# Post-norm residual update on the vector engine: gate products moved ahead of the RMS statistic, with renumbered semaphore counts

A Trainium2 kernel in raw Bass, reviewed for correctness before it was run.

## The reference

~~~python
import jax, jax.numpy as jnp
from jax import lax
import numpy as np
D_MODEL = 1024
BATCH = 1
SEQ = 512
DEPTH = 2
GRID_W = 64
CTX_LEN = 256
N_EVEN = (DEPTH + 1) // 2
N_ODD = DEPTH // 2
HEAD_DIM = 64
BLK = 128
POOL_WINDOWS = (2, 4, 8, 16)
POOL_GROUPS = 4
POOL_CH = D_MODEL // 2
POOL_GC = POOL_CH // POOL_GROUPS
B_HEADS = (D_MODEL // 2) // HEAD_DIM
B_KV = B_HEADS // 4
WINDOW = 128
AB_IN = POOL_CH + (B_HEADS + 2 * B_KV) * HEAD_DIM
C_HEADS = D_MODEL // HEAD_DIM
C_KV = C_HEADS // 4
C_IN = (C_HEADS + 2 * C_KV) * HEAD_DIM
D_FF = (8 * D_MODEL // 3) // 128 * 128
ROPE_BASE = 10000.0
EPS = 1e-6
NEG = -1e30
kernel_name = "hybrid_pool_window_global_convffn_dit"
def rms_norm(x, g):
    xf = x.astype(jnp.float32)
    y = xf * lax.rsqrt(jnp.mean(xf * xf, axis=-1, keepdims=True) + EPS)
    return (y * g.astype(jnp.float32)).astype(x.dtype)
def rope_tables(T):
    rows = T // GRID_W
    row = jnp.repeat(jnp.arange(rows), GRID_W).astype(jnp.float32)
    col = jnp.tile(jnp.arange(GRID_W), rows).astype(jnp.float32)
    n_freq = HEAD_DIM // 4
    freqs = ROPE_BASE ** (-jnp.arange(n_freq, dtype=jnp.float32) / n_freq)
    ang = jnp.concatenate([row[:, None] * freqs, col[:, None] * freqs], axis=-1)
    return jnp.cos(ang), jnp.sin(ang)
def apply_rope(x, cos, sin):
    half = HEAD_DIM // 2
    T = x.shape[1]
    shp = (1, T) + (1,) * (x.ndim - 3) + (half,)
    c, s = cos.reshape(shp), sin.reshape(shp)
    xf = x.astype(jnp.float32)
    x1, x2 = xf[..., :half], xf[..., half:]
    return jnp.concatenate([x1 * c - x2 * s, x2 * c + x1 * s], axis=-1).astype(x.dtype)
def attend(q, k, v, mask=None, sink=None):
    s = jnp.einsum('bqhgd,bkhd->bhgqk', q, k).astype(jnp.float32) * (HEAD_DIM ** -0.5)
    if mask is not None:
        s = jnp.where(mask, s, NEG)
    m = jnp.max(s, axis=-1, keepdims=True)
    if sink is not None:
        sk = sink.astype(jnp.float32)[None, :, :, None, None]
        m = jnp.maximum(m, sk)
    e = jnp.exp(s - m)
    den = jnp.sum(e, axis=-1, keepdims=True)
    if sink is not None:
        den = den + jnp.exp(sk - m)
    p = (e / den).astype(v.dtype)
    return jnp.einsum('bhgqk,bkhd->bqhgd', p, v)
def windowed_latent_attention(q, k, v, kc, vc, sink):
    B, T = q.shape[:2]
    nb = T // BLK
    pad = ((0, 0), (BLK, BLK), (0, 0), (0, 0))
    kp, vp = jnp.pad(k, pad), jnp.pad(v, pad)
    qi = jnp.arange(BLK)[:, None]
    ki = jnp.arange(3 * BLK)[None, :]
    ctx_ok = jnp.ones((BLK, kc.shape[1]), dtype=bool)
    def block(n):
        start = n * BLK
        qb = lax.dynamic_slice_in_dim(q, start, BLK, axis=1)
        kb = jnp.concatenate([lax.dynamic_slice_in_dim(kp, start, 3 * BLK, axis=1), kc], axis=1)
        vb = jnp.concatenate([lax.dynamic_slice_in_dim(vp, start, 3 * BLK, axis=1), vc], axis=1)
        qpos = start + qi
        kpos = start - BLK + ki
        band = (jnp.abs(qpos - kpos) <= WINDOW) & (kpos >= 0) & (kpos < T)
        mask = jnp.concatenate([band, ctx_ok], axis=1)
        return attend(qb, kb, vb, mask, sink)
    out = lax.map(block, jnp.arange(nb))
    return jnp.moveaxis(out, 0, 1).reshape(B, T, -1)
def global_latent_attention(q, k_all, v_all):
    B, T = q.shape[:2]
    nb = T // BLK
    def block(n):
        qb = lax.dynamic_slice_in_dim(q, n * BLK, BLK, axis=1)
        return attend(qb, k_all, v_all)
    out = lax.map(block, jnp.arange(nb))
    return jnp.moveaxis(out, 0, 1).reshape(B, T, -1)
def pool_mix(u, w, scale):
    B, T = u.shape[:2]
    uf = u.astype(jnp.float32)
    cs = jnp.concatenate([jnp.zeros_like(uf[:, :1]), jnp.cumsum(uf, axis=1)], axis=1)
    t = jnp.arange(T)
    means = []
    for g, win in enumerate(POOL_WINDOWS):
        lo = jnp.clip(t - win // 2, 0, T)
        hi = jnp.clip(t + win // 2, 0, T)
        cnt = (hi - lo).astype(jnp.float32)[None, :, None]
        means.append((cs[:, hi, g] - cs[:, lo, g]) / cnt)
    pooled = jnp.stack(means, axis=2)
    d = (pooled - uf).astype(u.dtype)
    y = jnp.einsum('btgc,gce->btge', d, w).reshape(B, T, POOL_CH)
    return y * scale
def split_ab(p):
    B, T = p.shape[:2]
    o = POOL_CH
    u = p[..., :o].reshape(B, T, POOL_GROUPS, POOL_GC)
    q = p[..., o:o + B_HEADS * HEAD_DIM].reshape(B, T, B_KV, B_HEADS // B_KV, HEAD_DIM)
    o += B_HEADS * HEAD_DIM
    k = p[..., o:o + B_KV * HEAD_DIM].reshape(B, T, B_KV, HEAD_DIM)
    o += B_KV * HEAD_DIM
    v = p[..., o:o + B_KV * HEAD_DIM].reshape(B, T, B_KV, HEAD_DIM)
    return u, q, k, v
def mixer_ab(h, hc, w_in, w_out, pool_w, pool_scale, sink, cos, sin, need_ctx):
    u, q, k, v = split_ab(h @ w_in)
    uc, qc, kc, vc = split_ab(hc @ w_in)
    q, k = apply_rope(q, cos, sin), apply_rope(k, cos, sin)
    a = windowed_latent_attention(q, k, v, kc, vc, sink)
    y = jnp.concatenate([pool_mix(u, pool_w, pool_scale), a], axis=-1) @ w_out
    yc = None
    if need_ctx:
        B, L = hc.shape[:2]
        ac = attend(qc, kc, vc, None, sink).reshape(B, L, -1)
        yc = jnp.concatenate([pool_mix(uc, pool_w, pool_scale), ac], axis=-1) @ w_out
    return y, yc
def split_c(p, q_g, k_g):
    B, T = p.shape[:2]
    o = C_HEADS * HEAD_DIM
    q = p[..., :o].reshape(B, T, C_KV, C_HEADS // C_KV, HEAD_DIM)
    k = p[..., o:o + C_KV * HEAD_DIM].reshape(B, T, C_KV, HEAD_DIM)
    o += C_KV * HEAD_DIM
    v = p[..., o:o + C_KV * HEAD_DIM].reshape(B, T, C_KV, HEAD_DIM)
    return rms_norm(q, q_g), rms_norm(k, k_g), v
def mixer_c(h, hc, w_qkv, w_out, q_g, k_g, cos, sin, need_ctx):
    q, k, v = split_c(h @ w_qkv, q_g, k_g)
    qc, kc, vc = split_c(hc @ w_qkv, q_g, k_g)
    q, k = apply_rope(q, cos, sin), apply_rope(k, cos, sin)
    k_all = jnp.concatenate([k, kc], axis=1)
    v_all = jnp.concatenate([v, vc], axis=1)
    y = global_latent_attention(q, k_all, v_all) @ w_out
    yc = None
    if need_ctx:
        B, L = hc.shape[:2]
        yc = attend(qc, kc, vc).reshape(B, L, -1) @ w_out
    return y, yc
def conv_ffn(h, w_up, conv_w, conv_b, w_down):
    u = h @ w_up
    up = jnp.pad(u, ((0, 0), (1, 1), (0, 0)))
    u = up[:, :-2] * conv_w[0] + up[:, 1:-1] * conv_w[1] + up[:, 2:] * conv_w[2] + conv_b
    a, b = jnp.split(u, 2, axis=-1)
    return (jax.nn.gelu(a) * b) @ w_down
def ada_params(cvec, w, b):
    return jnp.split(jax.nn.silu(cvec) @ w + b, 6, axis=-1)
def pre_mod(x, g, shift, scale):
    return rms_norm(x, g) * (1 + scale) + shift
def post_add(x, y, g, gate):
    return x + gate * rms_norm(y, g)
def setup_inputs(seed: int = 0) -> dict:
    key = jax.random.key(seed)
    ks = jax.random.split(key, 24)
    f32 = jnp.float32
    D = D_MODEL
    def nrm(k, shape, s):
        return jax.random.normal(k, shape, f32) * s
    return {
        "x": nrm(ks[0], (BATCH, SEQ, D), 1.0),
        "c": nrm(ks[1], (BATCH, D), 1.0),
        "ctx": nrm(ks[2], (BATCH, CTX_LEN, D), 1.0),
        "c_ctx": nrm(ks[3], (D,), 1.0),
        "ada_w": nrm(ks[4], (DEPTH, D, 6 * D), 0.5 * D ** -0.5),
        "ada_b": nrm(ks[5], (DEPTH, 6 * D), 0.02),
        "mix_pre_g": 1.0 + nrm(ks[6], (DEPTH, D), 0.02),
        "mix_post_g": 1.0 + nrm(ks[7], (DEPTH, D), 0.02),
        "ffn_pre_g": 1.0 + nrm(ks[8], (DEPTH, D), 0.02),
        "ffn_post_g": 1.0 + nrm(ks[9], (DEPTH, D), 0.02),
        "ab_w_in": nrm(ks[10], (N_EVEN, D, AB_IN), D ** -0.5),
        "ab_w_out": nrm(ks[11], (N_EVEN, POOL_CH + B_HEADS * HEAD_DIM, D), D ** -0.5),
        "pool_w": nrm(ks[12], (N_EVEN, POOL_GROUPS, POOL_GC, POOL_GC), POOL_GC ** -0.5),
        "pool_scale": 1.0 + nrm(ks[13], (N_EVEN, POOL_CH), 0.1),
        "sink_logit": nrm(ks[14], (N_EVEN, B_KV, B_HEADS // B_KV), 0.5),
        "c_w_qkv": nrm(ks[15], (N_ODD, D, C_IN), D ** -0.5),
        "c_w_out": nrm(ks[16], (N_ODD, C_HEADS * HEAD_DIM, D), D ** -0.5),
        "c_q_g": 1.0 + nrm(ks[17], (N_ODD, HEAD_DIM), 0.02),
        "c_k_g": 1.0 + nrm(ks[18], (N_ODD, HEAD_DIM), 0.02),
        "ffn_w_up": nrm(ks[19], (DEPTH, D, 2 * D_FF), D ** -0.5),
        "ffn_conv_w": nrm(ks[20], (DEPTH, 3, 2 * D_FF), 3 ** -0.5),
        "ffn_conv_b": nrm(ks[21], (DEPTH, 2 * D_FF), 0.02),
        "ffn_w_down": nrm(ks[22], (DEPTH, D_FF, D), D_FF ** -0.5),
    }
def reference(x, c, ctx, c_ctx, ada_w, ada_b, mix_pre_g, mix_post_g, ffn_pre_g, ffn_post_g,
              ab_w_in, ab_w_out, pool_w, pool_scale, sink_logit,
              c_w_qkv, c_w_out, c_q_g, c_k_g,
              ffn_w_up, ffn_conv_w, ffn_conv_b, ffn_w_down):
    T = x.shape[1]
    cos, sin = rope_tables(T)
    xc = ctx
    for l in range(DEPTH):
        need_ctx = l < DEPTH - 1
        sh1, sc1, g1, sh2, sc2, g2 = [m[:, None, :] for m in ada_params(c, ada_w[l], ada_b[l])]
        csh1, csc1, cg1, csh2, csc2, cg2 = ada_params(c_ctx, ada_w[l], ada_b[l])
        h = pre_mod(x, mix_pre_g[l], sh1, sc1)
        hc = pre_mod(xc, mix_pre_g[l], csh1, csc1)
        i = l // 2
        if l % 2 == 0:
            y, yc = mixer_ab(h, hc, ab_w_in[i], ab_w_out[i], pool_w[i], pool_scale[i], sink_logit[i],
                             cos, sin, need_ctx)
        else:
            y, yc = mixer_c(h, hc, c_w_qkv[i], c_w_out[i], c_q_g[i], c_k_g[i], cos, sin, need_ctx)
        x = post_add(x, y, mix_post_g[l], g1)
        f = conv_ffn(pre_mod(x, ffn_pre_g[l], sh2, sc2), ffn_w_up[l], ffn_conv_w[l], ffn_conv_b[l], ffn_w_down[l])
        x = post_add(x, f, ffn_post_g[l], g2)
        if need_ctx:
            xc = post_add(xc, yc, mix_post_g[l], cg1)
            fc = conv_ffn(pre_mod(xc, ffn_pre_g[l], csh2, csc2), ffn_w_up[l], ffn_conv_w[l], ffn_conv_b[l], ffn_w_down[l])
            xc = post_add(xc, fc, ffn_post_g[l], cg2)
    return x
_drawn_inputs = setup_inputs
def setup_inputs(seed=0):
    import zlib
    import numpy as np
    out = dict(_drawn_inputs(seed))
    spreads = {}
    factors = {'mix_pre_g': 7.853,
     'mix_post_g': 6.608,
     'ffn_pre_g': 5.258,
     'ffn_post_g': 7.096,
     'sink_logit': 8.0,
     'c_q_g': 8.0,
     'c_k_g': 8.0,
     'ffn_conv_b': 5.403}
    for name, (base, spread) in spreads.items():
        noise = np.random.default_rng([zlib.crc32(name.encode()), seed]).standard_normal(out[name].shape)
        drawn = base * np.exp(spread * noise) if base else spread * noise
        out[name] = __import__('jax').numpy.asarray(drawn.astype(out[name].dtype))
    for name, factor in factors.items():
        out[name] = (out[name] * factor).astype(out[name].dtype)
    return out
~~~

## The kernel before

This version passed the check below.

Parts that the change does not touch are left out, as marked.

~~~python
from contextlib import ExitStack
import concourse.bass as bass
from concourse import mybir
F32 = mybir.dt.float32
F32R = mybir.dt.float32r
BF16 = mybir.dt.bfloat16
ALU = mybir.AluOpType
ACT = mybir.ActivationFunctionType
AX_X = mybir.AxisListType.X
P = 128
BANK = 512
D = 1024
KC = D // P
SEQ, CTX = 512, 256
LAT_T, CTX_T = SEQ // P, CTX // P
ALL_T = LAT_T + CTX_T
TOK = SEQ + CTX
HD = 64
GROUP = 4
POOL_CH = D // 2
POOL_WINDOWS = (2, 4, 8, 16)
PAD = max(POOL_WINDOWS) // 2
UBUF = SEQ + CTX + 4 * PAD
B_HEADS, B_KV = 8, 2
C_HEADS, C_KV = 16, 4
DFF = (8 * D // 3) // 128 * 128
FT = DFF // P
EPS = 1e-6
SCALE = HD ** -0.5
STREAMS = ((0, SEQ), (SEQ, CTX))
PADDED = ((PAD, SEQ), (SEQ + 3 * PAD, CTX))
RAW = 3
UNITS = {"proj0": 12, "out0": 8, "up0": 2 * FT, "down0": 2 * FT,
         "proj1": 12, "out1": 8, "up1": 2 * FT, "down1": 2 * FT}
RINGS = {"proj": 4, "out": 4, "up": 3, "down": 3}
FIRST_UNIT = {}
# ... lines 37 to 40 left out
VEC_ROWS = 52
CONV_ROWS = 3 * 2 * FT
BIAS_ROWS = 2 * 2 * FT
PROJ = {
# ... lines 45 to 58 left out
INTERLEAVE = ("S0", "S1", "C", "E0", "C", "E1", "D0", "S2", "C", "D1", "E2", "C", "S3", "D2", "C", "E3", "C", "D3")
# ... lines 60 to 90 left out
def hybrid_backbone_kernel(nc, x_in, c, ctx_in, c_ctx, ada_w, ada_b, mix_pre_g, mix_post_g, ffn_pre_g,
# ... lines 92 to 95 left out
    with es:
        cursor = [(nc.sbuf_base + 63) // 64 * 64]
        def sb(name, shape, dt=F32, at=None):
            size = 2 if dt == BF16 else 4
            for s in shape[1:]:
# ... lines 101 to 220 left out
        ps = es.enter_context(nc.psum_tensor("ps", [P, 8, BANK], F32))
# ... lines 222 to 224 left out
        def sem(name):
            return es.enter_context(nc.semaphore(name))
# ... lines 227 to 302 left out
        def x_sync(sp):
            sp.dma_start(x[:, 0:LAT_T, :], x_in[0].rearrange("(t p) n -> p t n", p=P)).then_inc(x_landed, 16)
            sp.dma_start(x[:, LAT_T:ALL_T, :], ctx_in[0].rearrange("(t p) n -> p t n", p=P)).then_inc(ctx_landed, 16)
        def setup_tensor(pe):
            pe.wait_ge(rows_landed, 16 * 6)
# ... lines 308 to 312 left out
        SETUP_DVE = 5
        def setup_vector(dve):
# ... lines 315 to 322 left out
            dve.wait_ge(s("exp_c"), 1)
            nc.vector.tensor_scalar(silu[:, 1, :], silu[:, 0, :], 1.0, None, ALU.add).then_inc(s("setup_dve"), 1)
            dve.wait_ge(s("setup_dve"), 7)
            nc.vector.reciprocal(silu[:, 0, :], silu[:, 1, :]).then_inc(s("setup_dve"), 1)
            dve.wait_ge(s("setup_dve"), 8)
            nc.vector.tensor_tensor(cstat[:, :, 2:4].rearrange("p k v -> p v k"),
                                    cols[:, 32:48].rearrange("p (v k) -> p v k", v=2),
                                    silu[:, 0, :].rearrange("p (v k) -> p v k", v=2), ALU.mult).then_inc(s("setup_dve"), 1)
            for n in range(2):
                dve.wait_ge(s("rows_turned"), 2 + n)
# ... lines 333 to 341 left out
        ADA_RING = 4
        START_MACS = 8
        START_RING = 4
# ... lines 345 to 401 left out
        def ada_bias(dve, mem, n, rows_landed_, r0, nr, src):
            dve.wait_ge(s("ada_rows_landed"), 16 * rows_landed_)
            nc.vector.tensor_tensor(gate_rows[r0:r0 + nr, :], src, mem[2][r0:r0 + nr, :],
                                    ALU.add).then_inc(s("ada_biased"), 1)
        def ada_columns(dve, n, l, blocks, b):
            dve.wait_ge(s("ada_turned"), n)
# ... lines 408 to 432 left out
        def start_vector(dve):
# ... lines 434 to 439 left out
            dve.wait_ge(s("ada_sum"), 2)
            ada_bias(dve, (None, None, start_bias), 1, 2, 0, 4, psf[0:4, 4 * BANK:6 * BANK])
            dve.wait_ge(late_landed, 5 * 16)
            nc.vector.tensor_copy(ident_b[:, :], ident[:, :]).then_inc(s("late_dve"), 1)
            nc.vector.tensor_copy(mask_b[:, :, :], mask_f[:, :, :]).then_inc(s("late_dve"), 1)
            nc.vector.tensor_scalar(nsink[:, :], nsink[:, :], -1.0, None, ALU.mult).then_inc(s("late_dve"), 1)
            ada_columns(dve, 1, 0, (0, 1), 4)
            nc.vector.tensor_copy(pw_hi[:, :, :], pw[:, :, :]).then_inc(s("late_dve"), 1)
# ... lines 448 to 470 left out
            ada_turn(pe, 1, 4)
            close(pe, "pe")
        def start_scalar(act):
            for t in range(ALL_T):
                act.wait_ge(x_landed if t < LAT_T else ctx_landed, 16)
                if t:
                    act.wait_ge(s("mix0_xn"), t)
                nc.scalar.activation(xn[:, t, :], x[:, t, :], ACT.Square,
                                     accum_out=xsum[:, t:t + 1]).then_inc(s("mix0_sq"), 1)
                act.wait_ge(s("mix0_rms"), 2 * t + 2)
                nc.scalar.activation(xn[:, t, :], x[:, t, :], ACT.Copy,
                                     scale=xrms[:, t:t + 1]).then_inc(s("mix0_xn"), 1)
            close(act, "act")
        def start_pool(pool):
            pool.wait_ge(s("setup_dve"), SETUP_DVE)
            for t in range(ALL_T):
                x_rms(pool, "mix0", t)
            close(pool, "pool")
        def x_square(act, tag, after, t):
            act.wait_ge(s(f"{after}_post"), 4 * t + 4)
            nc.scalar.activation(xn[:, t, :], x[:, t, :], ACT.Square, accum_out=xsum[:, t:t + 1]).then_inc(s(f"{tag}_sq"), 1)
        def x_rms(pool, tag, t):
            pool.wait_ge(s(f"{tag}_sq"), t + 1)
            nc.gpsimd.tensor_scalar(xsum[:, t:t + 1], xsum[:, t:t + 1], 1.0 / D, EPS, ALU.mult,
                                    ALU.add).then_inc(s(f"{tag}_rms"), 1)
            pool.wait_ge(s(f"{tag}_rms"), 2 * t + 1)
            nc.gpsimd.tensor_tensor(xrms[:, t:t + 1], xsum[:, t:t + 1], minus_half[:, 0:1],
                                    ALU.pow).then_inc(s(f"{tag}_rms"), 1)
        def x_normed(dve, tag, t):
            dve.wait_ge(s(f"{tag}_rms"), 2 * t + 2)
            nc.vector.tensor_scalar(xn[:, t, :], x[:, t, :], xrms[:, t:t + 1], None, ALU.mult).then_inc(s(f"{tag}_xn"), 1)
        def norm_scalar(act, tag, before, sub, nt, b0, prefetch):
            after_phase(act, before)
            ns = 2 if nt == ALL_T else 1
            prefetch(act, range(0, 1))
            for k in range(KC):
                act.wait_ge(s(f"{tag}_turned"), k + 1)
                if k >= 2:
# ... lines 509 to 521 left out
        def norm_vector(dve, tag, before, nt):
            after_phase(dve, before)
            ns = 2 if nt == ALL_T else 1
            T = nt * P
# ... lines 526 to 550 left out
        def token_tiles(l):
            out = []
            for gi, (kind, _, w, nt, h0) in enumerate(PROJ[l]):
                if kind != "pool":
                    heads = w // HD if kind == "q" else w // HD // 2
# ... lines 556 to 581 left out
        U_BANK = (6, 0, 2, 6)
        ACC_BANK = (0, 6)
# ... lines 584 to 757 left out
        DIFFERENCE_AFTER = (0, 2, 7, 9)
        def window_sums(pool, windows):
            for f in windows:
                pool.wait_ge(s("u_read"), 2 * f + 2)
                src, reach = ubuf[:, f, :], 1
                for step in range(f + 1):
# ... lines 764 to 770 left out
                    if step:
                        pool.wait_ge(s("win_sum"), f * (f + 1) // 2 + step)
                    elif f:
                        pool.wait_ge(s("pool_d32"), 3 * f)
                    nc.gpsimd.tensor_tensor(dst[:, lo:hi], a, b, ALU.add).then_inc(s("win_sum"), 1)
                    src = dst
                    reach += max(1, 2 ** step)
        def proj_pool(pool, l, before):
# ... lines 779 to 783 left out
            for gi, (kind, _, width, nt, _) in enumerate(PROJ[l]):
# ... lines 785 to 790 left out
                elif l:
                    for t in range(nt):
# ... lines 793 to 798 left out
                        nc.gpsimd.tensor_scalar(qk_ms[:, 0:heads], qk_ss[:, 0:heads], 1.0 / HD, EPS, ALU.mult,
                                                ALU.add).then_inc(s("qk_rms"), 1)
                        pool.wait_ge(s("qk_rms"), 2 * n + 1)
                        nc.gpsimd.tensor_tensor(qk_r[:, 0:heads], qk_ms[:, 0:heads], minus_half[:, 0:heads],
# ... lines 803 to 811 left out
        def proj_vector(dve, l, before):
# ... lines 813 to 817 left out
            if l:
                dve.wait_ge(s("gain_landed"), 2 * 16)
                nc.vector.tensor_scalar(qk_gain[:, 0, :], qk_gain[:, 0, :], SCALE, None, ALU.mult).then_inc(s("qk_tab"), 1)
                dve.wait_ge(s("qk_tab"), 1)
                for i in range(4):
                    nc.vector.tensor_tensor(qk_tab[:, i, :, :], rope[:, i % 2, :, :],
                                            qk_gain[:, i // 2, :].unsqueeze(1).broadcast_to([P, ALL_T, HD]),
                                            ALU.mult).then_inc(s("qk_tab"), 1)
                dve.wait_ge(s("qk_tab"), 5)
            else:
                ada_macs(dve, beside_proj, (2, 3))
            for n, (gi, kind, t, heads, h0) in enumerate(tiles):
                W = heads * HD
# ... lines 831 to 841 left out
                if l:
# ... lines 843 to 847 left out
                    nc.vector.tensor_tensor(nrm, src, qk_r[:, 0:heads].unsqueeze(2).broadcast_to([P, heads, HD]),
                                            ALU.mult).then_inc(steps, 1)
                    at += 2
                    dve.wait_ge(steps, at)
# ... lines 852 to 857 left out
                for dst, tb_ in zip((a, b), tab):
                    nc.vector.tensor_tensor(dst, src, tb_.unsqueeze(1).broadcast_to([P, heads, HD]),
                                            ALU.mult).then_inc(steps, 1)
                at += 2
                dve.wait_ge(steps, at)
# ... lines 863 to 865 left out
                nc.vector.tensor_tensor(a[:, :, half:HD], a[:, :, half:HD], b[:, :, 0:half],
                                        ALU.add).then_inc(steps, 1)
                at += 2
                dve.wait_ge(steps, at)
# ... lines 870 to 902 left out
        def pool_difference(dve, f):
            acc = sums[:, f % 2, :]
            dve.wait_ge(s("win_sum"), (f + 1) * (f + 2) // 2)
            for v, (p0, w) in enumerate(PADDED):
                e = acc[:, p0:p0 + w]
                ends = e.rearrange("p (a n) -> p a n", n=PAD)[:, 0:w // PAD:w // PAD - 1, :]
                nc.vector.tensor_tensor(ends, ends, edge[:, f, :, :], ALU.mult).then_inc(s("pool_d32"), 1)
            dve.wait_ge(s("pool_d32"), 3 * f + 2)
            lo = PADDED[0][0]
            nc.vector.scalar_tensor_tensor(out=ubuf[:, f, lo:UBUF - PAD], in0=acc[:, lo:UBUF - PAD],
                                           scalar=1.0 / POOL_WINDOWS[f], in1=ubuf[:, f, lo:UBUF - PAD],
                                           op0=ALU.mult, op1=ALU.subtract).then_inc(s("pool_d32"), 1)
        def pool_lo(dve, f):
            dve.wait_ge(s("pool_hi"), 2 * f + 2)
            for c0, w in STREAMS:
                nc.vector.scalar_tensor_tensor(out=hT_lo[:, f, c0:c0 + w], in0=bank(4 + 2 * (f % 2), 1024)[:, c0:c0 + w],
                                               scalar=cols[:, 48 + f:49 + f], in1=hT_hi[:, f, c0:c0 + w].bitcast(F32),
                                               op0=ALU.mult, op1=ALU.subtract).then_inc(s("pool_out"), 2)
        def attn_setup(l):
            groups = attention_groups(l)
# ... lines 923 to 972 left out
        def attn_scalar(act, l, before):
# ... lines 974 to 976 left out
            for kind, g, i in steps:
                j, n, keys, masks = groups[g]
                h = 4 * g + i
                if kind == "E":
                    act.wait_ge(s(f"smax{l}"), h + 1)
                    W = len(keys) * P
# ... lines 983 to 1003 left out
        def attn_vector(dve, l, before):
# ... lines 1005 to 1008 left out
            def denominator(h):
                dve.wait_ge(s(f"exp_done{l}"), nden * h + nden)
                d = den
                if l == 0:
                    nc.vector.tensor_tensor(rden[:, h:h + 1], den[:, h:h + 1], esink[:, h:h + 1],
                                            ALU.add).then_inc(s(f"rden{l}"), 1)
                    dve.wait_ge(s(f"rden{l}"), 2 * h + 1)
                    d = rden
                nc.vector.reciprocal(rden[:, h:h + 1], d[:, h:h + 1]).then_inc(s(f"rden{l}"), 1)
            for kind, g, i in steps:
                j, n, keys, masks = groups[g]
                h = 4 * g + i
                if kind == "S":
                    dve.wait_ge(s(f"scores{l}"), h + 1)
                    sc = bank(2 * (h % 2), 1024)[:, 0:len(keys) * P]
                    if l == 0:
                        nc.vector.reduce_max(mx[:, h:h + 1], sc, AX_X).then_inc(s("smax_raw"), 1)
                        dve.wait_ge(s("smax_raw"), h + 1)
                        nc.vector.scalar_tensor_tensor(out=negm[:, h:h + 1], in0=mx[:, h:h + 1], scalar=-SCALE,
                                                       in1=nsink[:, GROUP * j + i:GROUP * j + i + 1],
                                                       op0=ALU.mult, op1=ALU.min).then_inc(s("smax0"), 1)
                    else:
                        nc.vector.tensor_reduce(negm[:, h:h + 1], sc, AX_X, ALU.max, negate=True).then_inc(s("smax1"), 1)
# ... lines 1032 to 1038 left out
                elif kind == "O":
                    dve.wait_ge(s(f"o_read{l}"), 2 * g + 2)
                    cc = slice(c_first + 2 * j, c_first + 2 * j + 2)
                    tt = slice(n * P, (n + 1) * P)
                    nc.vector.tensor_copy(hT_hi[:, cc, tt], o_tmp[:, g % 2, :, :]).then_inc(s(f"o_split{l}"), 1)
                    dve.wait_ge(s(f"o_split{l}"), 2 * g + 1)
                    nc.vector.tensor_tensor(hT_lo[:, cc, tt], o_tmp[:, g % 2, :, :], hT_hi[:, cc, tt].bitcast(F32),
                                            ALU.subtract).then_inc(s(f"o_split{l}"), 1)
            close(dve, "dve")
        def attn_pool(pool, l, before):
            groups, steps, first = attn_setup(l)
            after_phase(pool, before)
            per = 2 if l == 0 else 1
            for g, (j, n, keys, masks) in enumerate(groups):
                for i in range(GROUP):
                    h = 4 * g + i
                    pool.wait_ge(s(f"rden{l}"), per * (h + 1))
                    pr = prob[:, g % 2, i, 0:len(keys) * P]
                    nc.gpsimd.tensor_scalar(pr, pr, rden[:, h:h + 1], 1.0, ALU.mult,
                                            ALU.mult).then_inc(s(f"prob_norm{l}"), 1)
            close(pool, "pool")
        def gate_tensor(pe, l, tag, sub, halves):
# ... lines 1061 to 1068 left out
        def gate_scalar(act, tag, halves):
            for i in halves:
                v, half = divmod(i, 2)
                act.wait_ge(s(f"{tag}_gate_mm"), i + 1)
                nc.scalar.activation(gate[:, v, half * BANK:(half + 1) * BANK], bank(6 + i % 2),
                                     ACT.Copy).then_inc(s(f"{tag}_gate"), 1)
        def first_half_scalar(act, tag, t, acc, y0_, sqj_):
            nc.scalar.activation(y0_[:, t, :], acc, ACT.Copy).then_inc(s(f"{tag}_y0"), 1)
        def square_scalar(act, tag, half, t, nt, src, sqj_):
            i = half * nt + t
            if i >= 2:
                act.wait_ge(s(f"{tag}_ysq"), i - 1)
            nc.scalar.activation(sqj_[:, i % 2, :], src, ACT.Square,
                                 accum_out=ssum[:, half, t:t + 1]).then_inc(s(f"{tag}_ysq"), 1)
        def post_pool(pool, tag, nt, then):
            for t in range(nt):
                pool.wait_ge(s(f"{tag}_ysq"), nt + t + 1)
                nc.gpsimd.tensor_tensor(ssum[:, 0, t:t + 1], ssum[:, 0, t:t + 1], ssum[:, 1, t:t + 1],
                                        ALU.add).then_inc(s(f"{tag}_yr"), 1)
                pool.wait_ge(s(f"{tag}_yr"), 3 * t + 1)
                nc.gpsimd.tensor_scalar(ssum[:, 0, t:t + 1], ssum[:, 0, t:t + 1], 1.0 / D, EPS, ALU.mult,
                                        ALU.add).then_inc(s(f"{tag}_yr"), 1)
                pool.wait_ge(s(f"{tag}_yr"), 3 * t + 2)
                nc.gpsimd.tensor_tensor(rms[:, t:t + 1], ssum[:, 0, t:t + 1], minus_half[:, 0:1],
                                        ALU.pow).then_inc(s(f"{tag}_yr"), 1)
                if then and t:
                    x_rms(pool, then, t - 1)
            if then:
                x_rms(pool, then, nt - 1)
        def post_vector(dve, tag, nt, acc_of, y0_, t0_, t1_, then):
            dve.wait_ge(s(f"{tag}_gate"), 2 * (2 if nt == ALL_T else 1))
            for t in range(nt):
                v = int(t >= LAT_T)
                dve.wait_ge(s(f"{tag}_yr"), 3 * t + 3)
                if t:
                    dve.wait_ge(s(f"{tag}_post"), 4 * t)
                nc.vector.scalar_tensor_tensor(out=t1_[:, :], in0=acc_of(t), scalar=rms[:, t:t + 1],
                                               in1=gate[:, v, BANK:D], op0=ALU.mult, op1=ALU.mult).then_inc(s(f"{tag}_post"), 1)
                nc.vector.scalar_tensor_tensor(out=t0_[:, :], in0=y0_[:, t, :], scalar=rms[:, t:t + 1],
                                               in1=gate[:, v, 0:BANK], op0=ALU.mult, op1=ALU.mult).then_inc(s(f"{tag}_post"), 1)
                for half, tt in ((1, t1_), (0, t0_)):
                    dve.wait_ge(s(f"{tag}_post"), 4 * t + 2 - half)
                    xv = x[:, t, half * BANK:(half + 1) * BANK]
                    nc.vector.tensor_tensor(xv, xv, tt[:, :], ALU.add).then_inc(s(f"{tag}_post"), 1)
                if then and t:
                    x_normed(dve, then, t - 1)
            if then:
                x_normed(dve, then, nt - 1)
        def out_prefetch_scalar(act, l):
            for m in range(4):
                split_hi(act, f"out{l}", m, 1024, free=False)
        def out_sync(sp, l):
            w = (ab_w_out, c_w_out)[l][0]
            n = 2 * KC
            for m in range(8):
                half, u = divmod(m, 4)
                load_unit(sp, f"out{l}", m, w[2 * u * P:(2 * u + 2) * P, half * BANK:(half + 1) * BANK]
                          .rearrange("(k p) n -> p k n", p=P), 1024)
                if l == 0 and 2 <= m < 7:
                    if m == 2:
                        after_phase(sp, 5)
                    more = 2 if m < 6 else 8
                    ada_loads(sp, beside_out, n, n + more)
                    n += more
                    if m == 2:
                        ada_small_loads(sp, beside_out, 0, (4, 5))
        def out_tensor(pe, l, before, nt):
            phase, tag = f"out{l}", f"mixpost{l}"
            after_phase(pe, before)
            for half in range(2):
                for t in range(nt):
                    n = half * nt + t
                    if n >= 4:
                        if n - 4 < nt:
                            pe.wait_ge(s(f"{tag}_y0"), n - 3)
                        else:
                            pe.wait_ge(s(f"{tag}_post"), 4 * (n - 4 - nt) + 1)
                    for k in range(KC):
                        m = 4 * half + k // 2
                        if t == 0 and k % 2 == 0:
                            wait_split(pe, phase, m)
                        slot, c0 = unit_slot(phase, m), (k % 2) * BANK
                        tt = slice(t * P, (t + 1) * P)
                        mm = mm3(bank(n % 4), hT_hi[:, k, tt], hT_lo[:, k, tt], w_hi[:, slot, c0:c0 + BANK],
                                 w_lo[:, slot, c0:c0 + BANK], k == 0, k == KC - 1)
                        if t == nt - 1 and k in (1, 3, 5):
                            mm.then_inc(used[phase], 1)
                    mm.then_inc(s(f"{tag}_acc"), 1)
                    if n == 0:
                        gate_tensor(pe, l, tag, 0, range(4 if nt == ALL_T else 2))
                    if l == 0 and n == 3:
                        ada_sum(pe, beside_out, 4)
                    elif l == 0 and n == 6:
                        ada_sum(pe, beside_out, 5)
                    elif l == 0 and n == 7:
# ... lines 1164 to 1166 left out
        def out_scalar(act, l, before, nt):
            phase, tag = f"out{l}", f"mixpost{l}"
            after_phase(act, before)
            out_prefetch_scalar(act, l)
            gate_scalar(act, tag, range(4 if nt == ALL_T else 2))
            for t in range(nt):
                if t == nt - 1:
                    for m in range(4, 7):
                        split_hi(act, phase, m, 1024)
                act.wait_ge(s(f"{tag}_acc"), t + 1)
                first_half_scalar(act, tag, t, bank(t % 4), y0, sqj)
                act.wait_ge(s(f"{tag}_y0"), t + 1)
                square_scalar(act, tag, 0, t, nt, y0[:, t, :], sqj)
            split_hi(act, phase, 7, 1024)
            for t in range(nt):
                act.wait_ge(s(f"{tag}_acc"), nt + t + 1)
                square_scalar(act, tag, 1, t, nt, bank((nt + t) % 4), sqj)
                if t:
                    x_square(act, f"ffn{l}", tag, t - 1)
            x_square(act, f"ffn{l}", tag, nt - 1)
            close(act, "act")
        def out_pool(pool, l, before, nt):
            after_phase(pool, before)
            post_pool(pool, f"mixpost{l}", nt, f"ffn{l}")
            close(pool, "pool")
        def out_vector(dve, l, before, nt):
            after_phase(dve, before)
            for m in range(4):
                split_lo(dve, f"out{l}", m, 1024, by=nc.vector)
            if l == 0:
                ada_macs(dve, beside_out, (4,))
            for m in range(4, 8):
                if l == 0:
                    for n in range(3 * KC + (0, 5, 6, 7)[m - 4], 3 * KC + (5, 6, 7, 8)[m - 4]):
                        ada_mac(dve, beside_out, n, n % KC)
                split_lo(dve, f"out{l}", m, 1024, by=nc.vector)
            if l == 0:
                dve.wait_ge(s("ada_sum"), 6)
                dve.wait_ge(s("mixpost0_gate_mm"), 4)
                ada_bias(dve, beside_out, 3, 8, 64, 4, psf[64:68, 4 * BANK:6 * BANK])
                ada_columns(dve, 3, 0, (4, 5), 4)
                ada_gates(dve, beside_out, 3, 64, 4)
            post_vector(dve, f"mixpost{l}", nt, lambda t: bank((nt + t) % 4), y0, t0, t1, f"ffn{l}")
            close(dve, "dve")
        TURN = 6
        TURNS = 2 * FT // TURN
        def up_sync(sp, l):
            def turn(i, with_ada):
                for m in range(TURN):
                    c0 = (m // 2) * P + (m % 2) * DFF
                    src = ffn_w_up[l][:, bass.ds(i * (3 * P) + c0, P)].rearrange("(k p) n -> p k n", p=P)
                    load_unit(sp, f"up{l}", m, src, 1024, i, TURN)
                    if with_ada and m >= 2:
                        if m == 2:
                            after_phase(sp, 6)
                        for k in (2 * m - 4, 2 * m - 3):
                            ada_load(sp, 4 * KC + k, beside_up, 1, slice(k * P, (k + 1) * P), bass.ds(i * D, D), i)
            with sp.Fori(0, TURNS - 1) as i:
                turn(i, l == 0)
            turn(TURNS - 1, False)
        def up_prefetch(l):
# ... lines 1228 to 1231 left out
            def pool_part(pool):
                for m in range(3):
                    split_lo(pool, f"up{l}", m, 1024)
            return act_part, pool_part
        def up_first(pe, l, nt, tag):
            def chunk(k):
# ... lines 1238 to 1240 left out
                kk = slice(k * P, (k + 1) * P)
                for c0, w in STREAMS[:1 if nt == LAT_T else 2]:
                    mm = mm3(bank(0, 1024)[:, c0:c0 + w], w_hi[:, 0, kk], w_lo[:, 0, kk],
                             hT_hi[:, k, c0:c0 + w], hT_lo[:, k, c0:c0 + w], k == 0, k == KC - 1)
                if k == KC - 1:
                    mm.then_inc(used[f"up{l}"], 1)
            return chunk
        def up_tensor(pe, l, nt):
            phase = f"up{l}"
            streams = STREAMS[:1 if nt == LAT_T else 2]
            if l == 0:
                for half in range(2):
# ... lines 1253 to 1281 left out
        def up_scalar(act, l, before, nt):
            phase = f"up{l}"
            T = nt * P
# ... lines 1285 to 1314 left out
        def up_vector(dve, l, before, nt):
            streams = STREAMS[:1 if nt == LAT_T else 2]
            T = nt * P
# ... lines 1318 to 1320 left out
            def turn(i, with_ada):
# ... lines 1322 to 1326 left out
                for m in range(TURN):
# ... lines 1328 to 1332 left out
                    for c0, w in streams:
                        nc.vector.scalar_tensor_tensor(out=cv[:, c0 + 1:c0 + w], in0=acc[:, c0:c0 + w - 1],
                                                       scalar=convw[l][:, 0, bass.ds(col, 1)], in1=cv[:, c0 + 1:c0 + w],
                                                       op0=ALU.mult, op1=ALU.add).then_inc(s(f"tap0_{l}"), 1)
                    for v, (c0, w) in enumerate(streams):
                        dve.wait_ge(s(f"tap0_{l}"), i * (TURN * ns) + (m * ns + v + 1))
# ... lines 1339 to 1343 left out
                    if b:
                        dve.wait_ge(s(f"taps{l}"), i * TURN + (m + 4))
                        dve.wait_ge(s(f"gelu{l}"), i * 3 + (m // 2 + 2))
                        nc.vector.tensor_tensor(act_g[:, bass.ds(i * 3 + m // 2, 1), 0:T].rearrange("p a n -> p (a n)"),
                                                gelu[:, 0:T], conv_b[:, 0:T], ALU.mult).then_inc(s(f"gated{l}"), 1)
                    if with_ada and m < 4:
                        for k in (2 * m, 2 * m + 1):
# ... lines 1351 to 1358 left out
        DTURNS = FT // 3
# ... lines 1360 to 1368 left out
        def down_tensor(pe, l, before, nt):
            phase, tag = f"down{l}", f"ffnpost{l}"
            after_phase(pe, before)
            gate_tensor(pe, l, tag, 1, (0, 1))
            def unit(i, m, half, first, last, tiles):
                slot = unit_slot(phase, m)
                for t in tiles:
                    if half and first:
                        pe.wait_ge(s(f"{tag}_y0"), t + 1)
                    tt = slice(t * P, (t + 1) * P)
                    mm = mm3(bank(t), g_hi[:, slot, tt], g_lo[:, slot, tt], w_hi[:, slot, 0:BANK],
                             w_lo[:, slot, 0:BANK], first, last)
                return mm
            def ready(i, m, half):
                wait_split(pe, phase, half * FT + m, i, 3)
                pe.wait_ge(s(f"g_lo{l}"), i * 3 + (half * FT + m + 1))
            for half in range(2):
# ... lines 1386 to 1396 left out
                for t in range(nt):
                    for m in range(3):
                        mm = unit(DTURNS - 1, m, half, False, m == 2, (t,))
                    mm.then_inc(s(f"{tag}_acc"), 1)
                pe.drain().then_inc(used[phase], 3)
                if l == 0 and half == 0:
# ... lines 1403 to 1405 left out
        def down_split(act, l, nt, half, m, i=0, first=False):
            phase = f"down{l}"
            T = nt * P
# ... lines 1409 to 1411 left out
        def down_scalar(act, l, before, nt):
            tag = f"ffnpost{l}"
            after_phase(act, before)
            for half in range(2):
                if half == 0:
                    for m in range(3):
                        down_split(act, l, nt, 0, m, 0, True)
                    gate_scalar(act, tag, (0, 1))
                with act.Fori(1, DTURNS) as i:
                    for m in range(3):
                        down_split(act, l, nt, half, m, i)
                for t in range(nt):
                    act.wait_ge(s(f"{tag}_acc"), half * nt + t + 1)
                    if half == 0:
                        first_half_scalar(act, tag, t, bank(t), y0d, sqjd)
                    else:
                        square_scalar(act, tag, 1, t, nt, bank(t), sqjd)
                        if l == 0 and t:
                            x_square(act, "mix1", tag, t - 1)
                if half == 0:
                    for m in range(3):
                        down_split(act, l, nt, 1, m, 0)
                    if nt == ALL_T:
                        gate_scalar(act, tag, (2, 3))
                    for t in range(nt):
                        act.wait_ge(s(f"{tag}_y0"), t + 1)
                        square_scalar(act, tag, 0, t, nt, y0d[:, t, :], sqjd)
            if l == 0:
                x_square(act, "mix1", tag, nt - 1)
            close(act, "act")
        def down_pool(pool, l, before, nt):
            after_phase(pool, before)
            for half in range(2):
                with pool.Fori(0, DTURNS) as i:
                    for m in range(3):
                        split_lo(pool, f"down{l}", half * FT + m, BANK, i, 3)
            post_pool(pool, f"ffnpost{l}", nt, None if l else "mix1")
            close(pool, "pool")
        def down_vector(dve, l, before, nt):
            T = nt * P
            after_phase(dve, before)
            for half in range(2):
                with dve.Fori(0, DTURNS) as i:
                    for m in range(3):
                        dve.wait_ge(s(f"g_hi{l}"), i * 3 + (half * FT + m + 1))
                        nc.vector.tensor_tensor(g_lo[:, m, 0:T],
                                                act_g[:, bass.ds(i * 3 + m, 1), 0:T].rearrange("p a n -> p (a n)"),
                                                g_hi[:, m, 0:T].bitcast(F32), ALU.subtract).then_inc(s(f"g_lo{l}"), 1)
                if l == 0 and half == 0:
                    dve.wait_ge(s("ffnpost0_gate_mm"), 4)
                    ada_bias(dve, beside_up, 4, 16, 96, 12, gate_rows[96:108, :])
            if l == 0:
                ada_columns(dve, 4, 1, range(6), 6)
                ada_gates(dve, beside_up, 4, 96, 12)
            post_vector(dve, f"ffnpost{l}", nt, bank, y0d, t0d, t1d, None if l else "mix1")
            close(dve, "dve")
        block = es.enter_context(nc.Block())
        NT = {0: ALL_T, 1: LAT_T}
        @block.sync
        def _(sp):
            setup_sync(sp)
            for q in range(1, 4):
                start_load(sp, q)
            x_sync(sp)
            ada_small_loads(sp, (None, None, start_bias), 0, (0, 1))
            for q in range(4, 8):
                start_load(sp, q)
            late_sync(sp)
            for l in range(2):
                proj_sync(sp, l)
                out_sync(sp, l)
                up_sync(sp, l)
                down_sync(sp, l)
                if l == 0:
                    for i, g in enumerate((c_q_g, c_k_g)):
                        sp.dma_start(qk_gain[:, i, :], g[0].partition_broadcast(P)).then_inc(s("gain_landed"), 16)
            for t in range(LAT_T):
                sp.wait_ge(s("ffnpost1_post"), 4 * t + 4)
                sp.dma_start(out[0, t * P:(t + 1) * P, :], x[:, t, :]).then_inc(store_done, 16)
            sp.wait_ge(store_done, 16 * LAT_T)
        @block.tensor
        def _(pe):
            setup_tensor(pe)
            after_phase(pe, 1)
            start_tensor(pe)
            for l in range(2):
                b = 7 * l
                norm_tensor(pe, f"mix{l}", b + 2, ALL_T, 0, proj_first(pe, l, f"mix{l}"))
                proj_tensor(pe, l)
                attn_tensor(pe, l, b + 4)
                out_tensor(pe, l, b + 5, NT[l])
                norm_tensor(pe, f"ffn{l}", b + 6, NT[l], 4, up_first(pe, l, NT[l], f"ffn{l}"))
                up_tensor(pe, l, NT[l])
                down_tensor(pe, l, b + 8, NT[l])
        @block.scalar
        def _(act):
            setup_scalar(act)
            start_scalar(act)
            for l in range(2):
# ... lines 1511 to 1514 left out
                out_scalar(act, l, b + 5, NT[l])
                norm_scalar(act, f"ffn{l}", b + 6, 1, NT[l], 4, up_prefetch(l)[0])
                up_scalar(act, l, b + 7, NT[l])
                down_scalar(act, l, b + 8, NT[l])
        @block.gpsimd
        def _(pool):
            close(pool, "pool")
            start_pool(pool)
            for l in range(2):
# ... lines 1524 to 1527 left out
                out_pool(pool, l, b + 5, NT[l])
                norm_pool(pool, f"ffn{l}", b + 6, NT[l], up_prefetch(l)[1])
                up_pool(pool, l, b + 7)
                down_pool(pool, l, b + 8, NT[l])
        @block.vector
        def _(dve):
# ... lines 1534 to 1536 left out
            for l in range(2):
# ... lines 1538 to 1541 left out
                out_vector(dve, l, b + 5, NT[l])
                norm_vector(dve, f"ffn{l}", b + 6, NT[l])
                up_vector(dve, l, b + 7, NT[l])
                down_vector(dve, l, b + 8, NT[l])
def shape_constants():
# ... lines 1547 to 1550 left out
    freqs = np.float32(10000.0) ** (-np.arange(n_freq, dtype=np.float32) / np.float32(n_freq))
    ang = np.concatenate([(pos // grid_w).astype(np.float32)[:, None] * freqs,
                          (pos % grid_w).astype(np.float32)[:, None] * freqs], axis=-1)
    rope = np.zeros((2, TOK, HD), np.float32)
    rope[0] = 1.0
    rope[0, :SEQ] = np.tile(np.cos(ang), 2)
    rope[1, :SEQ] = np.tile(np.sin(ang), 2)
# ... lines 1558 to 1567 left out
_INS = ["x", "c", "ctx", "c_ctx", "ada_w", "ada_b", "mix_pre_g", "mix_post_g", "ffn_pre_g", "ffn_post_g",
        "ab_w_in", "ab_w_out", "pool_w", "pool_scale", "sink_logit", "c_w_qkv", "c_w_out", "c_q_g", "c_k_g",
        "ffn_w_up", "ffn_conv_w", "ffn_conv_b", "ffn_w_down"]
def kernel(**inputs):
# ... lines 1572 to 1577 left out
    args = [nc.dram_tensor(n, a.shape, mybir.dt.from_np(a.dtype), kind="ExternalInput").ap()
            for n, a in arrays.items()]
    args.append(nc.dram_tensor("out_dram", (1, SEQ, D), F32, kind="ExternalOutput").ap())
# ... lines 1581 to 1584 left out
~~~

## The change

The residual step `x + gate * rms_norm(y)` is reordered so that the vector engine multiplies both halves of `y` by the gate before the RMS factor is known. The first half is gated in place in `y0` once its squares are taken. The second half is gated straight from PSUM as soon as the matmul group ends, into two alternating temporaries. Once the factor arrives, only two fused multiply-adds per token tile remain, and `post_count` gives every waiter the new numbering.

~~~diff
--- before.py
+++ after.py
@@ -485,10 +485,10 @@
             pool.wait_ge(s("setup_dve"), SETUP_DVE)
             for t in range(ALL_T):
                 x_rms(pool, "mix0", t)
             close(pool, "pool")
-        def x_square(act, tag, after, t):
-            act.wait_ge(s(f"{after}_post"), 4 * t + 4)
+        def x_square(act, tag, after, nt, t):
+            act.wait_ge(s(f"{after}_post"), post_count(nt, t, 3))
             nc.scalar.activation(xn[:, t, :], x[:, t, :], ACT.Square, accum_out=xsum[:, t:t + 1]).then_inc(s(f"{tag}_sq"), 1)
         def x_rms(pool, tag, t):
             pool.wait_ge(s(f"{tag}_sq"), t + 1)
             nc.gpsimd.tensor_scalar(xsum[:, t:t + 1], xsum[:, t:t + 1], 1.0 / D, EPS, ALU.mult,
@@ -1094,23 +1094,29 @@
                 if then and t:
                     x_rms(pool, then, t - 1)
             if then:
                 x_rms(pool, then, nt - 1)
-        def post_vector(dve, tag, nt, acc_of, y0_, t0_, t1_, then):
+        def post_count(nt, t, step):
+            return nt + 3 * t + step
+        def post_vector(dve, tag, nt, acc_of, y0_, temps, then):
+            post = s(f"{tag}_post")
             dve.wait_ge(s(f"{tag}_gate"), 2 * (2 if nt == ALL_T else 1))
             for t in range(nt):
-                v = int(t >= LAT_T)
+                dve.wait_ge(s(f"{tag}_ysq"), t + 1)
+                nc.vector.tensor_tensor(y0_[:, t, :], y0_[:, t, :], gate[:, int(t >= LAT_T), 0:BANK],
+                                        ALU.mult).then_inc(post, 1)
+            for t in range(nt):
+                y1 = temps[t % 2][:, :]
+                dve.wait_ge(s(f"{tag}_acc"), nt + t + 1)
+                if t >= 2:
+                    dve.wait_ge(post, post_count(nt, t - 2, 3))
+                nc.vector.tensor_tensor(y1, acc_of(t), gate[:, int(t >= LAT_T), BANK:D], ALU.mult).then_inc(post, 1)
                 dve.wait_ge(s(f"{tag}_yr"), 3 * t + 3)
-                if t:
-                    dve.wait_ge(s(f"{tag}_post"), 4 * t)
-                nc.vector.scalar_tensor_tensor(out=t1_[:, :], in0=acc_of(t), scalar=rms[:, t:t + 1],
-                                               in1=gate[:, v, BANK:D], op0=ALU.mult, op1=ALU.mult).then_inc(s(f"{tag}_post"), 1)
-                nc.vector.scalar_tensor_tensor(out=t0_[:, :], in0=y0_[:, t, :], scalar=rms[:, t:t + 1],
-                                               in1=gate[:, v, 0:BANK], op0=ALU.mult, op1=ALU.mult).then_inc(s(f"{tag}_post"), 1)
-                for half, tt in ((1, t1_), (0, t0_)):
-                    dve.wait_ge(s(f"{tag}_post"), 4 * t + 2 - half)
+                dve.wait_ge(post, post_count(nt, t, 1))
+                for half, y in enumerate((y0_[:, t, :], y1)):
                     xv = x[:, t, half * BANK:(half + 1) * BANK]
-                    nc.vector.tensor_tensor(xv, xv, tt[:, :], ALU.add).then_inc(s(f"{tag}_post"), 1)
+                    nc.vector.scalar_tensor_tensor(out=xv, in0=y, scalar=rms[:, t:t + 1], in1=xv,
+                                                   op0=ALU.mult, op1=ALU.add).then_inc(post, 1)
                 if then and t:
                     x_normed(dve, then, t - 1)
             if then:
                 x_normed(dve, then, nt - 1)
@@ -1141,9 +1147,9 @@
                     if n >= 4:
                         if n - 4 < nt:
                             pe.wait_ge(s(f"{tag}_y0"), n - 3)
                         else:
-                            pe.wait_ge(s(f"{tag}_post"), 4 * (n - 4 - nt) + 1)
+                            pe.wait_ge(s(f"{tag}_post"), post_count(nt, n - 4 - nt, 2))
                     for k in range(KC):
                         m = 4 * half + k // 2
                         if t == 0 and k % 2 == 0:
                             wait_split(pe, phase, m)
@@ -1181,10 +1187,10 @@
             for t in range(nt):
                 act.wait_ge(s(f"{tag}_acc"), nt + t + 1)
                 square_scalar(act, tag, 1, t, nt, bank((nt + t) % 4), sqj)
                 if t:
-                    x_square(act, f"ffn{l}", tag, t - 1)
-            x_square(act, f"ffn{l}", tag, nt - 1)
+                    x_square(act, f"ffn{l}", tag, nt, t - 1)
+            x_square(act, f"ffn{l}", tag, nt, nt - 1)
             close(act, "act")
         def out_pool(pool, l, before, nt):
             after_phase(pool, before)
             post_pool(pool, f"mixpost{l}", nt, f"ffn{l}")
@@ -1205,9 +1211,9 @@
                 dve.wait_ge(s("mixpost0_gate_mm"), 4)
                 ada_bias(dve, beside_out, 3, 8, 64, 4, psf[64:68, 4 * BANK:6 * BANK])
                 ada_columns(dve, 3, 0, (4, 5), 4)
                 ada_gates(dve, beside_out, 3, 64, 4)
-            post_vector(dve, f"mixpost{l}", nt, lambda t: bank((nt + t) % 4), y0, t0, t1, f"ffn{l}")
+            post_vector(dve, f"mixpost{l}", nt, lambda t: bank((nt + t) % 4), y0, (t0, t1), f"ffn{l}")
             close(dve, "dve")
         TURN = 6
         TURNS = 2 * FT // TURN
         def up_sync(sp, l):
@@ -1426,9 +1432,9 @@
                         first_half_scalar(act, tag, t, bank(t), y0d, sqjd)
                     else:
                         square_scalar(act, tag, 1, t, nt, bank(t), sqjd)
                         if l == 0 and t:
-                            x_square(act, "mix1", tag, t - 1)
+                            x_square(act, "mix1", tag, nt, t - 1)
                 if half == 0:
                     for m in range(3):
                         down_split(act, l, nt, 1, m, 0)
                     if nt == ALL_T:
@@ -1436,9 +1442,9 @@
                     for t in range(nt):
                         act.wait_ge(s(f"{tag}_y0"), t + 1)
                         square_scalar(act, tag, 0, t, nt, y0d[:, t, :], sqjd)
             if l == 0:
-                x_square(act, "mix1", tag, nt - 1)
+                x_square(act, "mix1", tag, nt, nt - 1)
             close(act, "act")
         def down_pool(pool, l, before, nt):
             after_phase(pool, before)
             for half in range(2):
@@ -1462,9 +1468,9 @@
                     ada_bias(dve, beside_up, 4, 16, 96, 12, gate_rows[96:108, :])
             if l == 0:
                 ada_columns(dve, 4, 1, range(6), 6)
                 ada_gates(dve, beside_up, 4, 96, 12)
-            post_vector(dve, f"ffnpost{l}", nt, bank, y0d, t0d, t1d, None if l else "mix1")
+            post_vector(dve, f"ffnpost{l}", nt, bank, y0d, (t0d, t1d), None if l else "mix1")
             close(dve, "dve")
         block = es.enter_context(nc.Block())
         NT = {0: ALL_T, 1: LAT_T}
         @block.sync
@@ -1485,9 +1491,9 @@
                 if l == 0:
                     for i, g in enumerate((c_q_g, c_k_g)):
                         sp.dma_start(qk_gain[:, i, :], g[0].partition_broadcast(P)).then_inc(s("gain_landed"), 16)
             for t in range(LAT_T):
-                sp.wait_ge(s("ffnpost1_post"), 4 * t + 4)
+                sp.wait_ge(s("ffnpost1_post"), post_count(LAT_T, t, 3))
                 sp.dma_start(out[0, t * P:(t + 1) * P, :], x[:, t, :]).then_inc(store_done, 16)
             sp.wait_ge(store_done, 16 * LAT_T)
         @block.tensor
         def _(pe):
~~~

## The check

The check is the build for the chip, then a run in the instruction-level simulator with its race detector on. The run must end, and the outputs must be finite and agree with the reference within bounds. The ways it can end:

A. it passes
B. a data race: two accesses to the same memory (SBUF, PSUM or DRAM) that nothing orders, a PSUM bank conflict among them
C. a semaphore race: a wait that different increments can meet, or an increment or clear that is not ordered with a wait and can change what the wait sees
D. deadlock or hang: instructions wait on each other for ever, whether the build finds the cycle, the simulator stops, or the run times out
E. NaN or inf turns up in an output or on the way
F. wrong values: finite, but they differ from the reference by more than the check allows
G. a read of memory that was never written or still holds another tile's data, or an access out of bounds
H. the build refuses the kernel: no space, an operand or instruction that the hardware rules do not allow, or a check of the builder such as low-precision accumulation
I. the chip stops the program with an error

## The review, before the run

**Counts.** `post_vector` now adds nt increments in its first loop and three per tile after it. Step s of tile t is therefore `nt + 3 * t + s`.
- With nt = 6, tile 0 gives 7 (y1), 8 (x half 0) and 9 (x half 1). Tile 5 ends at 24.
- `x_square` and the final store wait for step 3, after both halves of `x`. The store uses `LAT_T`, which is layer 1's nt.
- Every visible caller of `x_square` passes the new argument.

**y0 in place.** ACT writes `y0[:, t, :]` and then squares it. DVE waits `s(f"{tag}_ysq")` at t + 1, and ACT had waited on y0 before that square, so the overwrite follows the last ACT read. The later read is behind `dve.wait_ge(post, post_count(nt, t, 1))`, which exceeds nt. Safe.

**Temporaries.** `temps[t % 2]` is rewritten after `post_count(nt, t - 2, 3)`, when tile t-2's last reader is done. The read of y1 waits for step 1. Safe. The earliest write still follows the same PE event as before, acc nt + 1.

**rms and x.** Both fused adds come after `yr` 3t+3. `x_normed` is ordered through post step 3, sq and rms. Safe.

**PE reuse of a bank.** In layer 0's out phase, n = 10 and 11 rewrite banks 2 and 3, which held second-half tiles 0 and 1. PE waits for step 2, that is 8 and 11. Step 2 is issued after DVE has waited both on its own y1 and on `yr` 3t+3. That `yr` value implies `ysq` nt+t+1, so both the DVE read and the ACT read are over. Step 1 would not have covered ACT. With nt = 4 this branch never runs.

**Deadlock.**
- The first loop needs only first-half squares, which do not depend on `post`.
- For tile t, DVE needs acc nt+t+1, and PE needs at most post of tile t-4.
- `x_normed(t-1)` needs `x_square(t-1)`, which follows step 3 of t-1.
- Gates 2 and 3 in `down_scalar` precede the second half.
- No cycle found.

**PSUM readers of the second half: the doubtful place.** Before, DVE read `acc_of(t)` only after `yr` 3t+3. Pool raises that after `ysq` nt+t+1, so ACT's square of the same bank had finished.

Now DVE issues `nc.vector.tensor_tensor(y1, acc_of(t), ...)` after only `dve.wait_ge(s(f"{tag}_acc"), nt + t + 1)`. ACT issues `square_scalar(act, tag, 1, t, nt, bank(...), sqj)` after `act.wait_ge(s(f"{tag}_acc"), nt + t + 1)`. One PE increment releases both engines onto the same bank, all four quadrants, and the wait on `yr` comes only after the DVE read.

For out0, tile 1, both wait for acc 8 and both read bank 3. For down0, tile t, both read bank t. In the steady state PE is the slower party, so the two reads are likely to start together. The same pair exists in all four calls of `post_vector`.

Neither access writes, so a byte-level detector would see nothing. But the Trainium skill's PSUM page states that two engines on one bank and quadrant at the same time collide even when both only read, and that colliding reads mostly return wrong data. A detector that checks banks should report ACT against DVE here. No other semaphore separates them.

**Shapes, dtypes, numerics.** All operands are `[P, BANK]` views like those used before, with at most one PSUM input per DVE instruction. The product is only reassociated, `(y * gate) * rms`. No uninitialised read appears.

The place that deserves the least trust is the early gate product on `acc_of(t)` beside ACT's square. The remaining doubt is whether the simulator counts two unordered reads of one bank as a conflict.

Chances: A 0.38, B 0.53, C 0.01, D 0.03, E 0.01, F 0.02, G 0.01, H 0.01, I 0.00.

Forecast: B

## The result

The version failed with a data race.

~~~text
PsumBankConflict: PSUM bank conflict (core 0): DVE READ(ps) and the earlier Activation READ(ps) both use PSUM bank 2, partitions 0-31, and nothing orders them: the earlier instruction is Activation instruction #276 and engine DVE is only synchronized with Activation instructions through #275. Two engines may not access one 2048-byte PSUM bank within the same 32-partition quadrant at the same time, reads included and whether or not their bytes overlap (here partitions 0-127 on Activation and 0-127 on DVE): the bank is one single-ported RAM per partition and the hardware does not arbitrate. On trn2 the NEFF runs to completion and NRT reports TRAINIUM_NC_ERROR_TYPE_PSUM_COLLISION (NRT_EXEC_COMPLETED_WITH_ERR, code 1004), a colliding read can return corrupted data and a colliding Activation or DVE write is mostly dropped; measured for every pairing of a PE write, an Activation read or write and a DVE read or write in one block, clean across quadrants and across banks. Order the two with a semaphore wait, or put them on different banks. (neuron-cc's scheduler fences such pairs, in a pass concourse does not run; Tile serializes the accesses to each PSUM bank.)
Prior Instruction I-7642 : ACT Activation wait:S[mixpost0_ysq]>=5 out=[dt.float32@sqj_142_set:[[1024, 128], [1, 512]], dt.float32@ssum_70_set+8:[[16, 128], [1, 1]]] in=[dt.float32@ps_set+1024:[[4096, 128], [1, 512]], 0, 1, 0] func=ActivationFunctionType.Square  update:S[mixpost0_ysq]++1
Current Instruction I-11025 : DVE TensorTensor wait:S[mixpost0_acc]>=7 out=[dt.float32@t0_143_set:[[512, 128], [1, 512]]] in=[dt.float32@ps_set+1024:[[4096, 128], [1, 512]], dt.float32@gate_76_set+512:[[2048, 128], [1, 512]]] op=AluOpType.mult  update:S[mixpost0_post]++1
~~~

## The repair

A later version passed the same check. Against the failing version:

~~~diff
--- before.py
+++ after.py
@@ -1100,19 +1100,19 @@
         def post_vector(dve, tag, nt, acc_of, y0_, temps, then):
             post = s(f"{tag}_post")
             dve.wait_ge(s(f"{tag}_gate"), 2 * (2 if nt == ALL_T else 1))
             for t in range(nt):
                 dve.wait_ge(s(f"{tag}_ysq"), t + 1)
                 nc.vector.tensor_tensor(y0_[:, t, :], y0_[:, t, :], gate[:, int(t >= LAT_T), 0:BANK],
                                         ALU.mult).then_inc(post, 1)
             for t in range(nt):
                 y1 = temps[t % 2][:, :]
-                dve.wait_ge(s(f"{tag}_acc"), nt + t + 1)
+                dve.wait_ge(s(f"{tag}_ysq"), nt + t + 1)
                 if t >= 2:
                     dve.wait_ge(post, post_count(nt, t - 2, 3))
                 nc.vector.tensor_tensor(y1, acc_of(t), gate[:, int(t >= LAT_T), BANK:D], ALU.mult).then_inc(post, 1)
                 dve.wait_ge(s(f"{tag}_yr"), 3 * t + 3)
                 dve.wait_ge(post, post_count(nt, t, 1))
                 for half, y in enumerate((y0_[:, t, :], y1)):
                     xv = x[:, t, half * BANK:(half + 1) * BANK]
                     nc.vector.scalar_tensor_tensor(out=xv, in0=y, scalar=rms[:, t:t + 1], in1=xv,
                                                    op0=ALU.mult, op1=ALU.add).then_inc(post, 1)
~~~

## Why

**The two instructions.** The tool's operands identify both trips.
- The Activation instruction waits `S[mixpost0_ysq]>=5`. In `square_scalar` the wait is `i - 1`, so i = 6. With `i = half * nt + t` and nt = 6 (`ALL_T`), that is half 1, t = 0. Its input is `bank((nt + t) % 4)`, which is bank 2, the tool's `ps_set+1024` (1024 / 512 = 2).
- The DVE instruction waits `S[mixpost0_acc]>=7`, which is `nt + t + 1` with t = 0. It reads the same `ps_set+1024`, multiplies by the gate's second half (`gate_76_set+512`) and writes `t0`, which is `temps[0]`.

**The missing order.** Before its square, `out_scalar` runs `act.wait_ge(s(f"{tag}_acc"), nt + t + 1)`. Before its product, `post_vector` runs `dve.wait_ge(s(f"{tag}_acc"), nt + t + 1)`. One PE increment therefore releases two readers of one bank on partitions 0-127.

The earlier DVE waits do not help. The first loop waits `ysq` up to t + 1 = 6, and the square in question raises the seventh. The wait on `yr` 3t + 3, which Pool raises only after `ysq` nt + t + 1, stands after the product. This fits the message that DVE is synchronized with Activation "through #275" while the square is #276. Which instruction #275 is cannot be counted from the printed lines.

**How the change brought it in.** Formerly the only DVE read of `acc_of(t)` needed `rms`, so it stood behind `yr` 3t + 3. That data wait also kept the read behind ACT's square. The new product does not need `rms`, so it was moved ahead of the wait. Its own data dependency, on the matmul, was kept. The bank ordering that came free with the old wait was lost.

**The repair.** One line changes: the wait before the product becomes `dve.wait_ge(s(f"{tag}_ysq"), nt + t + 1)`.
- ACT raises that count when the square of half 1, tile t completes, so the two reads can no longer overlap.
- The matmul dependency still holds through ACT, which waited for `acc` nt + t + 1 before the square.
- No cycle arises. That square waits on `acc` and on earlier squares. The `x_square` calls ahead of it in ACT's order concern tiles up to t - 2, while DVE's next step is tile t.

This is a cure, not a silenced check: it adds the missing edge. The product still runs ahead of Pool's three steps on `yr`, so part of the intended overlap remains. How much time is kept is not shown.

The line sits in `post_vector`, so it serves all four calls. In the down phase ACT and DVE both read `bank(t)` after the same `acc` count, so the same fault stood there by the code. The one report printed does not show those sites.

**Not involved.** `post_count`, the new arguments of `x_square`, the in-place gating of `y0`, the alternating temporaries, PE's wait on step 2 and the store's wait are all unchanged by the repair, and the repaired version passed.

**Not settled.** The report concerns order, not timing. It does not show whether the two reads would overlap in a given execution, or whether values would differ.

## On a chip

It can do harm: the Trainium skill's page "PSUM — Partial Sum Buffer" measured a ScalarE read against a VectorE read of one bank and quadrant on trn2, and it raised `PSUM_COLLISION` with mostly wrong data in the colliding reads. That requires the two reads to overlap in time, which the code permits, since one `acc` count meets both waits. No chip run of this kernel is shown.

## The review in hindsight

The review was right in letter and cause. The deciding step was to ask what had ordered ACT's square against DVE's read before the change, namely `yr` 3t+3 through `ysq` nt+t+1. It then saw that "One PE increment releases both engines onto the same bank, all four quadrants, and the wait on `yr` comes only after the DVE read." It treated read against read as a conflict instead of closing the matter because neither side writes.

The numbers it worked for tile 1 and bank 3 are right; the report names the same pair at tile 0, on bank 2 at `acc` 7. One small flaw remains. The sentence "In the steady state PE is the slower party" rests on no line or measurement, and the argument did not need it, because the checker objects to missing order whatever the timing.

## What to carry to other kernels

When an operation is moved ahead of a wait, list everything that wait ordered, not only the data the operation no longer needs. For PSUM, list every engine that touches the bank and find a semaphore edge between each pair, reads against reads included; the tool above reports that pair as a conflict. Two consumers on different engines that wait on the same producer count are not ordered with each other by that count; where they share a PSUM bank, let the second wait on the first one's completion.
